# A change to a kernel

A Trainium2 kernel in raw Bass. Each change is traced through the code before it is run; then its result is given, and at the end why.

## The inputs

From the reference program:

~~~python
D_MODEL = 1024
BATCH = 1
SEQ = 2048
DEPTH = 1
DEC_BATCH = 1
DEC_SEQ = 64
PAST_LEN = 1024
CHUNK = 64
A_HEADS = 6
A_HEAD_DIM = 64
A_WIDTH = A_HEADS * A_HEAD_DIM
A_PAST_CHUNKS = 8
A_PAST_ROWS = A_PAST_CHUNKS * CHUNK
A_BAND = A_PAST_ROWS + CHUNK
A_REL_MIN = -(CHUNK - 1)
A_REL_MAX = 128
A_REL_SIZE = A_REL_MAX - A_REL_MIN + 1
ATT_SCALE = A_HEAD_DIM ** -0.5
B_HEADS = 6
B_HEAD_DIM = 64
B_WIDTH = B_HEADS * B_HEAD_DIM
B_GROUPS = 2
B_HPG = B_HEADS // B_GROUPS
B_STATE = 128
B_CONV = 4
B_CONV_DIM = B_WIDTH + 2 * B_GROUPS * B_STATE
SSD_CHUNK = 128
C_GROUPS = 4
C_GROUP_DIM = 64
C_WIDTH = C_GROUPS * C_GROUP_DIM
C_CHUNK = 128
D_MIX = A_WIDTH + B_WIDTH + C_WIDTH
IN_SIZES = (A_WIDTH, A_WIDTH, A_WIDTH, B_WIDTH, B_CONV_DIM, B_HEADS, C_WIDTH, C_WIDTH)
N_IN = 3 * A_WIDTH + B_WIDTH + B_CONV_DIM + B_HEADS + 2 * C_WIDTH
D_FF = 2816
FFN_CONV = 3
DN_ALPHA = (2 * DEPTH) ** 0.25
DN_BETA = (8 * DEPTH) ** -0.25
LN_EPS = 1e-5
RMS_EPS = 1e-5
~~~

The reference program's inputs, by name, type and shape:

~~~text
x_prompt: float32 [1, 2048, 1024]
x_sample: float32 [1, 64, 1024]
cache_attn_k: float32 [1, 1, 512, 6, 64]
cache_attn_v: float32 [1, 1, 512, 6, 64]
state_ssm: float32 [1, 1, 6, 64, 128]
state_ssm_conv: float32 [1, 1, 3, 896]
state_ffn_conv: float32 [1, 1, 2, 5632]
ln_in_g: float32 [1024]
ln_in_b: float32 [1024]
w_in: float32 [1, 1024, 2950]
attn_rel_bias: float32 [1, 6, 192]
ssm_conv_w: float32 [1, 4, 896]
ssm_conv_b: float32 [1, 896]
ssm_dt_bias: float32 [1, 6]
ssm_a_log: float32 [1, 6]
ssm_d: float32 [1, 6]
gmlp_w: float32 [1, 4, 128, 128]
gmlp_b: float32 [1, 4, 128]
mix_norm_g: float32 [1, 1024]
w_out: float32 [1, 1024, 1024]
ln1_g: float32 [1, 1024]
ln1_b: float32 [1, 1024]
ffn_w_in: float32 [1, 1024, 5632]
ffn_conv_w: float32 [1, 3, 5632]
ffn_conv_b: float32 [1, 5632]
ffn_w_out: float32 [1, 2816, 1024]
ln2_g: float32 [1, 1024]
ln2_b: float32 [1, 1024]
~~~

## The kernel

This version passes the check below. Parts that the changes do not touch are left out, as marked.

~~~python
from contextlib import ExitStack
import concourse.bass as bass
from concourse import mybir
F32 = mybir.dt.float32
F32R = mybir.dt.float32r
ALU = mybir.AluOpType
ACT = mybir.ActivationFunctionType
P = 128
D = 1024
KD = D // P
SEQ = 2048
NSMP = 64
# ... lines 13 to 24 left out
KF = DFF // P
# ... lines 26 to 33 left out
def wait_if(eng, sem, value):
    if not isinstance(value, int) or value > 0:
        eng.wait_ge(sem, value)
def alone(eng):
    eng.nop(nofuse=True)
# ... lines 39 to 44 left out
class Place:
    def __init__(self, nc, ctx, stage):
        self.nc, self.ctx, self.stage = nc, ctx, stage
    def sb(self, name, shape, dt=F32):
        return self.ctx.enter_context(self.nc.sbuf_tensor(f"{self.stage}_{name}", shape, dt))
    def here(self):
        return -(-self.nc.sbuf_base // 32) * 32
    def over(self, name, at, shape, dt=F32):
        return self.nc.alloc_sbuf_tensor_at(f"{self.stage}_{name}", shape, dt, offset=at)
    def ps(self, name, shape):
        return self.ctx.enter_context(self.nc.psum_tensor(f"{self.stage}_{name}", shape, F32))
    def sem(self, name):
        return self.nc.alloc_semaphore(f"{self.stage}_{name}")
# ... lines 58 to 68 left out
def project_rows(nc, d):
    with nc.cleanup_on_exit(), ExitStack() as ctx:
# ... lines 71 to 73 left out
        NW = 1024 + HEADS + CW
        w_raw = m.sb("w_raw", [P, KD, NW])
        w_hi, w_lo = m.sb("w_hi", [P, KD, NW], F32R), m.sb("w_lo", [P, KD, NW], F32R)
# ... lines 77 to 87 left out
        w_loaded = [m.sem(f"w_loaded{k}") for k in range(KD)]
        w_hi_done, w_lo_done = m.sem("w_hi_done"), m.sem("w_lo_done")
# ... lines 90 to 99 left out
        def half(t):
# ... lines 101 to 109 left out
        with nc.Block() as block:
# ... lines 111 to 150 left out
                def step(t, p, i):
                    if not isinstance(t, int) or t + 2 <= NT:
                        pool.wait_ge(xg_done, t + 1)
                        alone(pool)
                        load_x(t + 2, p)
# ... lines 156 to 243 left out
                def step(t, p, i):
                    n = n_rows(t)
                    if not isinstance(t, int) or t + 1 <= NT:
                        lo(t + 1, 1 - p)
                    if not isinstance(t, int) or t + 2 <= NT:
                        norm(t + 2, p, i + 1)
                    dve.wait_ge(y_done, t + 1)
                    dve.wait_ge(act_out_done, t + 1)
                    if not (isinstance(t, int) and t < 2):
                        dve.wait_ge(y_stored[p], 64 * i)
                    dve.tensor_copy(v_out[:n, p, :], ps_y[:n, p, 0, 0:AW])
                    dve.tensor_copy(dt_out[:n, p, :HEADS], ps_y[:n, p, 2, 0:HEADS]).then_inc(vdt_done, 1)
                tiles(dve, step)
            @block.tensor
            def _(pe):
                pe.wait_ge(ident_done, 1)
                def turn(t, p):
# ... lines 261 to 293 left out
def project_features(nc, d):
    with nc.cleanup_on_exit(), ExitStack() as ctx:
# ... lines 296 to 301 left out
        W = 2 * AW + XBC
        w_raw = m.sb("w_raw", [P, 4, W])
        w_hi, w_lo = m.sb("w_hi", [P, KD, W], F32R), m.sb("w_lo", [P, KD, W], F32R)
# ... lines 305 to 313 left out
        w_loaded = [m.sem(f"w_loaded{k}") for k in range(4)]
        w_hi_done, w_lo_done = m.sem("w_hi_done"), m.sem("w_lo_done")
# ... lines 316 to 346 left out
        with nc.Block() as block:
            @block.sync
            def _(sp):
                for k in range(KD):
                    if k in (1, 3):
                        ks = half_features(k // 2)
# ... lines 353 to 359 left out
                def step(g, p, i):
                    n = width(g)
                    for j in range(NQK):
                        sp.wait_ge(qk_lo_done, NQK * g + j + 1)
                        alone(sp)
                        rows = slice(j * P, (j + 1) * P)
                        sp.dma_start(d["qk_hi"][rows, gcols(g)], qk_hi[:, j % 2, :n].bitcast(F32)).then_inc(qk_stored[j % 2], 16)
                        sp.dma_start(d["qk_lo"][rows, gcols(g)], qk_lo[:, j % 2, :n].bitcast(F32)).then_inc(qk_stored[j % 2], 16)
                    for j in range(NXBC):
                        sp.wait_ge(silu_done, NXBC * g + j + 1)
                        alone(sp)
                        sp.dma_start(d["xbc_t"][:, j, gcols(g)], conv_out[:, j % 2, :n]).then_inc(xbc_stored[j % 2], 16)
# ... lines 372 to 405 left out
                def step(g, p, i):
                    if not isinstance(g, int) or g + 2 <= NG:
                        pool.wait_ge(xt_lo_done, g + 2)
                        alone(pool)
                        load_xt(g + 2, p)
# ... lines 411 to 417 left out
            def _(act):
                for k in range(KD):
                    act.wait_ge(w_loaded[k % 4], 32 * (k // 4 + 1))
                    act.copy(w_hi[:, k, :], w_raw[:, k % 4, :]).then_inc(w_hi_done, 1)
                    if k in (0, 3):
                        ks = half_features(k // 3)
                        act.wait_ge(first_xt_loaded[k // 3], 16)
                        act.copy(xt_hi[:, 0, ks, :], xt[:, 0, ks, :]).then_inc(xt_hi_done, 1)
                def split_hi(g, p, i):
                    n = width(g)
                    act.wait_ge(xt_loaded[p], 16 * (i + p))
                    wait_if(act, y_done, NM * (g - 1))
                    act.copy(xt_hi[:, p, :, :n], xt[:, p, :, :n]).then_inc(xt_hi_done, 1)
# ... lines 431 to 462 left out
            def _(dve):
                for k in range(KD):
# ... lines 465 to 467 left out
                    if k in (0, 3):
                        ks = half_features(k // 3)
# ... lines 470 to 472 left out
                def split_lo(g, p):
                    n = width(g)
                    dve.wait_ge(xt_hi_done, g + 2)
                    dve.tensor_tensor(xt_lo[:, p, :, :n], xt[:, p, :, :n], xt_hi[:, p, :, :n].bitcast(F32),
                                      ALU.subtract).then_inc(xt_lo_done, 1)
# ... lines 478 to 566 left out
def attention(nc, d):
    with nc.cleanup_on_exit(), ExitStack() as ctx:
# ... lines 569 to 589 left out
        s_done, biased, ntop_done, exp_done = m.sem("s_done"), m.sem("biased"), m.sem("ntop_done"), m.sem("exp_done")
# ... lines 591 to 597 left out
        def tiles(eng, step, before_last=None):
# ... lines 599 to 610 left out
        def heads(eng, step, before_last=None):
            def tile_step(before, cur, after, p):
                for h in range(HEADS):
                    prev = (cur, p, h - 1) if h else (before, 1 - p, HEADS - 1) if before else None
                    nxt, nxt2 = [(cur, p, x) if x < HEADS else (after, 1 - p, x - HEADS) if after else None
# ... lines 616 to 618 left out
        def tile_count(b, p, each, ahead=0):
            return each * (b.t // 2 + ahead) if isinstance(b.t, int) else each // 2 * (b.t - p) + each * ahead
        with nc.Block() as block:
# ... lines 622 to 639 left out
                def step(before, cur, after, p):
                    if after is not None:
                        wait_if(sp, s_done, HEADS * cur.t)
                        alone(sp) if not isinstance(cur.t, int) else None
                        load(after, 1 - p)
# ... lines 645 to 673 left out
                def step(before, cur, after, p):
                    if before is not None:
                        store_o(before, 1 - p)
# ... lines 677 to 728 left out
                def step(prev, cur, nxt, nxt2):
                    if nxt2:
                        add_bias(nxt2)
                    take_rest(cur)
                    if prev:
                        normalise(prev)
# ... lines 735 to 767 left out
                def step(prev, cur, nxt, nxt2):
                    if nxt:
                        exp(nxt)
                    take_pt(cur)
# ... lines 772 to 777 left out
            def _(pe):
# ... lines 779 to 803 left out
                def turn(x):
# ... lines 805 to 835 left out
                def step(prev, cur, nxt, nxt2):
                    if nxt2:
                        score(nxt2)
                    turn(cur)
                    if prev:
                        out(prev)
# ... lines 842 to 864 left out
def ssd_and_gmlp(nc, d):
    with nc.cleanup_on_exit(), ExitStack() as ctx:
# ... lines 867 to 915 left out
        with nc.Block() as block:
# ... lines 917 to 933 left out
                def step(t, b, p, i):
                    n = n_rows(t)
                    sp.wait_ge(oc_done, t + 1)
                    alone(sp)
                    sp.dma_start(d["mixed"][tile_rows(t), 2 * AW:], oc[:n, p, :]).then_inc(o_stored[p], 16)
                    sp.wait_ge(ob_done, t + 1)
                    alone(sp)
                    sp.dma_start(d["mixed"][tile_rows(t), AW:2 * AW], ob[:n, p, :]).then_inc(o_stored[p], 16)
                    if not isinstance(t, int) or t + 4 <= NT:
                        load(t + 4, b)
# ... lines 944 to 978 left out
                def step(t, b, p, i):
                    if not isinstance(t, int) or t + 1 <= NT:
                        scale(t + 1, 1 - p)
                    back(t, b, p, i)
# ... lines 983 to 1009 left out
                def step(t, b, p, i):
                    if not isinstance(t, int) or t + 1 <= NT:
                        front(t + 1, 1 - p)
# ... lines 1013 to 1017 left out
            def _(dve):
# ... lines 1019 to 1061 left out
                def differences(t, p):
# ... lines 1063 to 1192 left out
def mix_out(nc, d):
    with nc.cleanup_on_exit(), ExitStack() as ctx:
        m = Place(nc, ctx, "mo")
        segs = [(0, AW), (AW, AW), (2 * AW, CW)]
        w_raw = m.sb("w_raw", [P, KD, D])
        w_hi, w_lo = m.sb("w_hi", [P, KD, D], F32R), m.sb("w_lo", [P, KD, D], F32R)
# ... lines 1199 to 1207 left out
        w_loaded = [m.sem(f"w_loaded{k}") for k in range(KD)]
        w_hi_done, w_lo_done, vec_loaded, g_mix_loaded = m.sem("w_hi_done"), m.sem("w_lo_done"), m.sem("vec_loaded"), m.sem("g_mix_loaded")
# ... lines 1210 to 1212 left out
        m_turned, m_hi_done, m_lo_done, mm_done = m.sem("m_turned"), m.sem("m_hi_done"), m.sem("m_lo_done"), m.sem("mm_done")
# ... lines 1214 to 1231 left out
        with nc.Block() as block:
# ... lines 1233 to 1252 left out
                def step(t, p, i):
                    if exists(t, 2):
                        load_mx(t + 2, p)
                    if exists(t, 2):
                        load_x(t + 2, p)
# ... lines 1258 to 1275 left out
                def step(t, p, i):
                    n = n_rows(t)
                    if not (isinstance(t, int) and t == NT):
                        pool.wait_ge(y_done, t + 1)
                        alone(pool)
                        pool.dma_start(d["x1_rows"][tile_rows(t), :], y[:n, p, :]).then_inc(y_stored[p], 16)
                    if not (isinstance(t, int) and t == 0):
                        store_yt(t - 1, 1 - p)
# ... lines 1284 to 1319 left out
                def step(t, p, i):
                    n = n_rows(t)
                    if exists(t, 1):
                        hi_m(t + 1, 1 - p)
                    if exists(t, 2):
                        squares(t + 2, p, i + 1)
                    act.wait_ge(var_done, t + 1)
                    act.activation(sd[:n, 1:2], sd[:n, 0:1], ACT.Sqrt).then_inc(sd_done, 1)
                    if not (isinstance(t, int) and t == 0):
                        take_yt(t - 1, 1 - p, i - 1 + p)
# ... lines 1330 to 1332 left out
            def _(dve):
# ... lines 1334 to 1363 left out
                def step(t, p, i):
# ... lines 1365 to 1384 left out
                    dve.tensor_scalar(sd[:n, 0:1], mv[:n, 1:2], EPS, None, ALU.add).then_inc(var_done, 1)
# ... lines 1386 to 1390 left out
                    dve.scalar_tensor_tensor(out=y[:n, p, :], in0=y[:n, p, :], scalar=mv[:n, 0:1], in1=g_ln[:n, :],
                                             op0=ALU.subtract, op1=ALU.mult).then_inc(gain_done, 1)
                    dve.wait_ge(gain_done, t + 1)
                    dve.scalar_tensor_tensor(out=y[:n, p, :], in0=y[:n, p, :], scalar=rs[:n, :], in1=b_ln[:n, :],
                                             op0=ALU.mult, op1=ALU.add).then_inc(y_done, 1)
                tiles(dve, step)
            @block.tensor
            def _(pe):
# ... lines 1399 to 1414 left out
                def step(t, p, i):
# ... lines 1416 to 1425 left out
                    if first:
                        for k in range(KD):
                            if k == 6:
                                turn_m(1, 1)
                            pe.wait_ge(w_lo_done, k + 1)
# ... lines 1431 to 1436 left out
                    last.then_inc(mm_done, 1)
# ... lines 1438 to 1441 left out
def ffn_up(nc, d):
    with nc.cleanup_on_exit(), ExitStack() as ctx:
        m = Place(nc, ctx, "fu")
        H = 2
        NQ = 3
        PW = 704
        KH = KD // 2
        WX = 356
        MT = 2 * KF
        NU = NQ * KF
        LASTP = SEQ - 2 * PW - 354
        GAP = H + LASTP
        SMP = GAP + H
        ORDER = (1, 2, 6, 5, 7, 3, 4)
# ... lines 1456 to 1468 stand in the diff
        vecs, states = m.sb("vecs", [P, 6, MT]), m.sb("states", [P, 4, MT])
# ... lines 1470 to 1476 left out
        xb_zeroed, rest_loaded = m.sem("xb_zeroed"), m.sem("rest_loaded")
# ... lines 1478 to 1483 stand in the diff
                                                              m.sem("gate_done"), m.sem("h_done"))
# ... lines 1485 to 1487 left out
        def width(q):
            return 354 if q == NQ - 1 else 352
        def units(eng, body):
            for q in range(NQ):
# ... lines 1492 to 1498 left out
        def is_first(q, j):
            return q == 0 and isinstance(j, int) and j == 0
        def before(q, j):
            return (q - 1, KF - 1) if isinstance(j, int) and j == 0 else (q, j - 1)
        def ahead(q, j, n):
            if isinstance(j, int) and j + n >= KF:
                return (q + 1, j + n - KF) if q + 1 < NQ else None
# ... lines 1506 to 1511 stand in the diff
            return (a[:, :, m_:m_ + 1] if isinstance(m_, int) else a[:, :, bass.ds(m_, 1)]).rearrange("p a b -> p (a b)")
        with nc.Block() as block:
            @block.sync
            def _(sp):
                def load_raw(q, j, p):
                    for half in range(2):
                        at = j * P + half * DFF
                        cols = slice(at, at + P) if isinstance(at, int) else bass.ds(at, P)
                        sp.dma_start(w_raw[:, p, half], d["ffn_w_in"][:, cols].rearrange("(k p) c -> p k c", p=P)).then_inc(raw_loaded[p], 16)
                def x_block(slot, ks, g, q, done):
                    r = PW * q + 352 * g + (2 if g and q == NQ - 1 else 0)
                    if g and q == NQ - 1:
                        sp.dma_start(xb[:, slot, :, 0:GAP], d["x1t"][:, ks, r - H:SEQ]).then_inc(done, 16)
                        sp.dma_start(xb[:, slot, :, SMP:SMP + NSMP], d["x1t"][:, ks, SEQ:ROWS]).then_inc(done, 16)
                    elif r == 0:
                        sp.dma_start(xb[:, slot, :, H:H + 352], d["x1t"][:, ks, 0:352]).then_inc(done, 16)
                    else:
                        sp.dma_start(xb[:, slot, :, 0:H + width(q)], d["x1t"][:, ks, r - H:r + width(q)]).then_inc(done, 16)
                def load_x(q):
                    lo_k, hi_k = slice(0, KH), slice(KH, KD)
# ... lines 1532 to 1542 left out
                load_raw(0, 1, 1)
                def store_h(q, j):
                    u = KF * q + j
                    k = slice(j, j + 1) if isinstance(j, int) else bass.ds(j, 1)
# ... lines 1547 to 1549 left out
                    alone(sp)
                    if q < NQ - 1:
                        sp.dma_start(d["h_t"][:, k, r0 + n:r0 + 2 * n].rearrange("p a c -> p (a c)"), val1[:, :n]).then_inc(h_stored[1], 16)
                    else:
                        sp.dma_start(d["h_t"][:, k, r0 + n:SEQ].rearrange("p a c -> p (a c)"), val1[:, :LASTP]).then_inc(h_stored[1], 16)
                        sp.dma_start(d["h_t"][:, k, SEQ:ROWS].rearrange("p a c -> p (a c)"), val1[:, GAP:GAP + NSMP]).then_inc(h_stored[1], 16)
# ... lines 1556 to 1576 stand in the diff
                sp.dma_start(d["prompt_ffn_conv"].rearrange("c (m p) -> (c m) p", p=P), states_t[:, 0, :]).then_inc(states_stored, 16)
                sp.dma_start(d["sample_ffn_conv"].rearrange("c (m p) -> (c m) p", p=P), states_t[:, 1, :]).then_inc(states_stored, 16)
                sp.wait_ge(states_stored, 32)
            def loaded_x(q):
                return 16 * (q + 1), (32 * (q + 1) if q < NQ - 1 else 32 * q + 64)
            def differences(eng, q):
                n = H + width(q)
                b11, b21, b12, b22 = (xb[:, s, :, :n] for s in (X_B11, X_B21, X_T1, X_B22))
                t1, t2, t3, t4 = (xb[:, s, :, :n] for s in (X_T1, X_T2, X_T3, X_T4))
                def t3_step():
# ... lines 1587 to 1589 left out
                    eng.wait_ge(xb_zeroed, 2 if q == NQ - 1 else 1)
                    if q:
                        eng.wait_ge(x_lo_done, 7 * q)
                    eng.tensor_tensor(t3, b22, b12, ALU.subtract).then_inc(t_done, 1)
                def t1_step():
                    eng.wait_ge(t_done, 4 * q + 1)
                    eng.tensor_tensor(t1, b12, b11, ALU.subtract).then_inc(t_done, 1)
                def t2_step():
                    eng.wait_ge(t_done, 4 * q + 2)
                    eng.tensor_tensor(t2, b22, t1, ALU.subtract).then_inc(t_done, 1)
                def t4_step():
                    eng.wait_ge(t_done, 4 * q + 3)
                    eng.tensor_tensor(t4, b21, t2, ALU.subtract).then_inc(t_done, 1)
                return t3_step, t1_step, t2_step, t4_step
            @block.gpsimd
# ... lines 1605 to 1624 stand in the diff
                    pool.wait_ge(conv_done, 4 * u + 3)
                    pool.wait_ge(gate_done, 2 * u + 2)
# ... lines 1627 to 1662 stand in the diff
                        act.copy(w_hi[:, p, W_A22], w_raw[:, p, 1, KH:]).then_inc(w_hi_done, 1)
                def split_x_hi(q, slot):
                    n = H + width(q)
                    if slot < 2:
                        act.wait_ge(xb_loaded[slot], 16 * (q + 1))
                        act.wait_ge(xb_zeroed, 1)
                    else:
                        act.wait_ge(t_done, 4 * q + {X_T2: 3, X_T1: 2, X_T3: 1, X_B22: 1, X_T4: 4}[slot])
                    if q:
                        act.wait_ge(mm_done, 7 * (KF * q - 1) + slot + 1)
                    act.copy(x_hi[:, slot, :, :n], xb[:, slot, :, :n]).then_inc(x_hi_done, 1)
                def tap0(q, j, which, out, src):
                    n = width(q)
                    mt = j + KF * (which in (1, 3))
                    alone(act)
                    act.activation(out, src[:, 0:n], ACT.Identity, bias=one(vecs[:, 3, :], mt), scale=one(vecs[:, 0, :], mt)).then_inc(tap0_done, 1)
                def tap0_c21(q, j):
                    u = KF * q + j
                    act.wait_ge(mm_done, 7 * u + 7)
# ... lines 1682 to 1686 left out
                def silu_c12(q, j):
                    u = KF * q + j
# ... lines 1689 to 1704 stand in the diff
                act.wait_ge(vec_done, 1)
                def body(q, j, p):
# ... lines 1707 to 1709 left out
                    nxt = ahead(q, j, 1)
                    turn = isinstance(j, int) and j == KF - 1 and q + 1 < NQ
                    if not is_first(q, j):
                        parity_of[0] = 1 - p
                        tap0_c21(*before(q, j))
                    act.wait_ge(mm_done, 7 * u + 1)
                    act.copy(p1[:, :w], ps_a[:, p, :w]).then_inc(copy_done, 1)
                    if not is_first(q, j):
# ... lines 1718 to 1725 stand in the diff
                        split_x_hi(q + 1, 1)
                    act.wait_ge(add_done, 3 * u + 1)
                    wait_if(act, h_done, 2 * (u - 2) + 2)
# ... lines 1729 to 1742 stand in the diff
                    wait_if(act, h_stored[1], stored1(u, q))
                    if q == NQ - 1:
# ... lines 1745 to 1752 stand in the diff
                    if q == NQ - 1:
                        act.wait_ge(gap_done, 2 * (u - KF * q) + 2)
                        keep_states(c12, j)
                    tap0(q, j, 0, gate1[:, :n], c12)
                    if turn:
                        split_x_hi(q + 1, 5)
                        split_x_hi(q + 1, 6)
                def keep_states(src, mt):
                    for e in range(2):
                        at = GAP - 2 + e
                        both = states[:, e:4:2, mt:mt + 1] if isinstance(mt, int) else states[:, e:4:2, bass.ds(mt, 1)]
                        last = act.copy(both.rearrange("p a b -> p (a b)"), src[:, at:SMP + NSMP:SMP + NSMP - GAP])
# ... lines 1765 to 1767 left out
                tap0_c21(NQ - 1, KF - 1)
                silu_c12(NQ - 1, KF - 1)
                act.wait_ge(states_turned, 1)
                act.copy(states_t[:, 0, :], ps_v[0:2 * MT, 0:P]).then_inc(states_done, 1)
# ... lines 1772 to 1783 stand in the diff
                        dve.tensor_tensor(w_lo[:, p, s], w_sum[:, p, s], w_hi[:, p, s].bitcast(F32),
                                          ALU.subtract).then_inc(w_lo_done, 1)
                    else:
                        dve.tensor_tensor(w_lo[:, p, W_A22], w_raw[:, p, 1, KH:], w_hi[:, p, W_A22].bitcast(F32),
                                          ALU.subtract).then_inc(w_lo_done, 1)
                def split_x_lo(q, slot):
                    n = H + width(q)
                    dve.wait_ge(x_hi_done, 7 * q + slot + 1)
                    dve.tensor_tensor(x_lo[:, slot, :, :n], xb[:, slot, :, :n], x_hi[:, slot, :, :n].bitcast(F32),
                                      ALU.subtract).then_inc(x_lo_done, 1)
                def taps(q, j, order, out, src):
# ... lines 1795 to 1798 left out
                    dve.scalar_tensor_tensor(out=out, in0=src[:, 1:1 + n], scalar=one(vecs[:, 1, :], mt), in1=out, op0=ALU.mult,
                                             op1=ALU.add).then_inc(tap1_done, 1)
                    dve.wait_ge(tap1_done, 4 * u + order)
# ... lines 1802 to 1820 stand in the diff
                    u = KF * q + j
                    dve.wait_ge(add_done, 3 * u + order)
                    dve.tensor_copy(dst[:, GAP:SMP], two(vecs[:, 4:6, :], mt)).then_inc(gap_done, 1)
                def body(q, j, p):
# ... lines 1825 to 1827 left out
                    nxt = ahead(q, j, 1)
                    turn = isinstance(j, int) and j == KF - 1 and q + 1 < NQ
                    if not is_first(q, j):
                        b = before(q, j)
# ... lines 1832 to 1848 stand in the diff
                    if q == NQ - 1:
# ... lines 1850 to 1864 stand in the diff
                units(dve, body)
                taps(NQ - 1, KF - 1, 3, gate1[:, :width(NQ - 1)], c12)
                taps(NQ - 1, KF - 1, 4, val0[:, :width(NQ - 1)], ps_a[:, 1])
            @block.tensor
            def _(pe):
# ... lines 1870 to 1873 left out
                last.then_inc(vec_turned, 1)
                pe.wait_ge(vec_done, 1)
# ... lines 1876 to 1881 stand in the diff
                    for k in range(KH):
                        wh, wl, xh, xl = w_hi[:, p, slot, k, :], w_lo[:, p, slot, k, :], x_hi[:, slot, k, :n], x_lo[:, slot, k, :n]
                        pe.matmul(out, wh, xh, start=first and k == 0, stop=False, skip_group_check=True)
                        pe.matmul(out, wh, xl, start=False, stop=False, skip_group_check=True)
                        last = pe.matmul(out, wl, xh, start=False, stop=k == KH - 1, skip_group_check=True)
# ... lines 1887 to 1907 stand in the diff
                pe.wait_ge(state_done, 2 * KF)
# ... lines 1909 to 1912 left out
def ffn_down(nc, d):
    with nc.cleanup_on_exit(), ExitStack() as ctx:
# ... lines 1915 to 1918 left out
        w_hi, w_lo = m.sb("w_hi", [P, KF, D], F32R), m.sb("w_lo", [P, KF, D], F32R)
        h_raw = m.sb("h_raw", [P, RING, PK, P])
        h_hi, h_lo = m.sb("h_hi", [P, RING, PK, P], F32R), m.sb("h_lo", [P, RING, PK, P], F32R)
        NRAW = 4
# ... lines 1923 to 1926 left out
        w_loaded = [m.sem(f"w_loaded{k}") for k in range(NRAW)]
        w_hi_done, w_lo_done, vec_loaded = m.sem("w_hi_done"), m.sem("w_lo_done"), m.sem("vec_loaded")
# ... lines 1929 to 1960 left out
        with nc.Block() as block:
            @block.sync
            def _(sp):
                def load_w(k):
                    if k >= NRAW:
                        sp.wait_ge(w_hi_done, k - NRAW + 1)
                        sp.wait_ge(w_lo_done, k - NRAW + 1)
                    sp.dma_start(raw[:, k % NRAW, :], d["ffn_w_out"][k * P:(k + 1) * P, :]).then_inc(w_loaded[k % NRAW], 16)
                def load_piece(t, c):
# ... lines 1970 to 1972 left out
                    sp.dma_start(h_raw[:, x.slot, :, :x.n], d["h_t"][:, PK * c:PK * (c + 1), tile_rows(t)]).then_inc(h_loaded[x.slot], 16)
# ... lines 1974 to 1987 left out
                def step(t, p, i):
                    for c in range(NPC):
                        load_piece(t, c)
                        if c == 8:
                            sp.wait_ge(y_stored[p], 16 * i)
                            alone(sp)
                            load_x(t, p)
# ... lines 1995 to 2006 left out
                def step(t, p, i):
                    store(t - 1, 1 - p)
# ... lines 2009 to 2024 left out
                def step(t, p, i):
                    for c in range(NPC):
                        hi(Piece(t, c))
                        if c == 1 and is_tile(t, 2):
                            root(0)
                        if c == 4:
                            root(t - 1)
# ... lines 2032 to 2077 left out
                def step(t, p, i):
                    for c in range(NPC):
                        lo(Piece(t, c))
                        if is_tile(t, 2) and c == 0:
                            norm(0, 0, 0)
                        if is_tile(t, 2) and c == 1:
                            finish(0, 0)
                        if c == 2:
                            norm(t - 1, 1 - p, i - 1 + p)
                        if c == 5:
                            finish(t - 1, 1 - p)
# ... lines 2089 to 2105 left out
                def step(t, p, i):
                    if not (isinstance(t, int) and t < 4):
                        pe.wait_ge(sum_done, t - 1)
                    for c in range(NPC):
                        multiply(Piece(t, c), p)
# ... lines 2111 to 2140 left out
    d.update({name: nc.dram_tensor(name, shape, dt, kind="Internal").ap() for name, shape, dt in SCRATCH})
# ... lines 2142 to 2153 left out
~~~

## The check

Each version is built for the chip and then run in the instruction-level simulator with its race detector on. The run must end, and the outputs must be finite and agree with the reference within bounds. A version can fail by a data race, a semaphore race, a deadlock, NaN or inf, wrong values, a read of memory that it has not written, or a refusal by the build. The simulator fills memory that was never written with NaN and refuses most reads of bytes that still belong to an earlier tile.

## Change 1, to the kernel above

~~~diff
--- before.py
+++ after.py
@@ -1456,13 +1456,16 @@
         SLOT = {p: i for i, p in enumerate(ORDER)}
         X_B11, X_B21, X_T2, X_T1, X_T3, X_B22, X_T4 = range(7)
         W_A11, W_A12, W_S2, W_S1, W_S3, W_S4, W_A22 = range(7)
+        CHUNK_OF = (0, 0, 1, 1, 2, 2, 3)
+        CHUNKS = [slice(W_A11, W_A12 + 1), slice(W_S2, W_S1 + 1), slice(W_S3, W_S4 + 1), slice(W_A22, W_A22 + 1)]
         xb = m.sb("xb", [P, 7, KH, WX])
         x_hi, x_lo = m.sb("x_hi", [P, 7, KH, WX], F32R), m.sb("x_lo", [P, 7, KH, WX], F32R)
         w_raw = m.sb("w_raw", [P, 2, 2, KD, P])
-        w_hi = m.sb("w_hi", [P, 2, 7, KH, P], F32R)
-        w_lo_at = m.here()
-        w_lo = m.sb("w_lo", [P, 2, 7, KH, P], F32R)
-        w_sum = m.over("w_sum", w_lo_at, [P, 2, 7, KH, P])
+        w_at = m.here()
+        w = m.sb("w", [P, 2, 7, 2, KH, P], F32R)
+        w_hi, w_lo = w[:, :, :, 0], w[:, :, :, 1]
+        w_sum = m.over("w_sum", w_at, [P, 2, 7, 2, KH, P])[:, :, :, 1]
+        w_split = nc.dram_tensor("fu_w_split", (KF, 7, P, 2 * KH * P), F32, kind="Internal").ap()
         part = m.sb("part", [P, 3, WX])
         c = m.sb("c", [P, 3, WX])
         gate0, gate1, val0, val1 = (m.sb("gate0", [P, 2, 354]), m.sb("gate1", [P, 354]), m.sb("val0", [P, 354]), m.sb("val1", [P, 354]))
@@ -1478,6 +1481,8 @@
         xb_loaded = [m.sem("xb_loaded0"), m.sem("xb_loaded1")]
         t_done, x_hi_done, x_lo_done = m.sem("t_done"), m.sem("x_hi_done"), m.sem("x_lo_done")
         raw_loaded = [m.sem("raw_loaded0"), m.sem("raw_loaded1")]
+        w_stored = [m.sem("w_stored0"), m.sem("w_stored1")]
+        w_loaded = [[m.sem(f"w_loaded{p}_{i}") for i in range(7)] for p in range(2)]
         s_done, w_hi_done, w_lo_done = m.sem("s_done"), m.sem("w_hi_done"), m.sem("w_lo_done")
         mm_done, copy_done, add_done, gap_done = m.sem("mm_done"), m.sem("copy_done"), m.sem("add_done"), m.sem("gap_done")
         tap0_done, tap1_done, conv_done, gate_done, h_done = (m.sem("tap0_done"), m.sem("tap1_done"), m.sem("conv_done"),
@@ -1506,6 +1511,10 @@
             return (q, j + n)
         def stored1(u, q):
             return 16 * u if q < NQ - 1 else 32 * u - 16 * KF * (NQ - 1)
+        def raws(j, p):
+            return 16 * (j - p) + 32
+        def stores(j, p):
+            return 32 * (j - p)
         def one(a, m_):
             return a[:, m_:m_ + 1] if isinstance(m_, int) else a[:, bass.ds(m_, 1)]
         def two(a, m_):
@@ -1556,21 +1565,45 @@
                     sp.wait_ge(h_done, 2 * u + 2)
                     alone(sp)
                     sp.dma_start(d["h_t"][:, k, r0:r0 + n].rearrange("p a c -> p (a c)"), val0[:, :n]).then_inc(h_stored[0], 16)
+                def split_rows(j, slots):
+                    k = slice(j, j + 1) if isinstance(j, int) else bass.ds(j, 1)
+                    return w_split[k, slots].rearrange("a s p c -> p (a s) c")
+                def store_w(j, p, chunk):
+                    sp.wait_ge(w_lo_done, 4 * j + chunk + 1)
+                    alone(sp)
+                    s = CHUNKS[chunk]
+                    sp.dma_start(split_rows(j, s), w[:, p, s].bitcast(F32).rearrange("p s h k c -> p s (h k c)")).then_inc(w_stored[p], 16)
+                def load_w(q, j, p, slot):
+                    sp.wait_ge(mm_done, 7 * (KF * q + j - 2) + slot + 1)
+                    alone(sp)
+                    sp.dma_start(w[:, p, slot:slot + 1].bitcast(F32).rearrange("p s h k c -> p s (h k c)"),
+                                 split_rows(j, slice(slot, slot + 1))).then_inc(w_loaded[p][slot], 16)
+                for chunk in range(4):
+                    store_w(0, 0, chunk)
                 def body(q, j, p):
-                    u = KF * q + j
-                    nxt = ahead(q, j, 2)
-                    if nxt:
-                        sp.wait_ge(w_lo_done, 4 * u + 4)
-                        sp.wait_ge(s_done, 4 * u + 4)
+                    nxt2 = ahead(q, j, 2)
+                    last_two = isinstance(j, int) and j >= KF - 2
+                    if q == 0 and not last_two:
+                        sp.wait_ge(w_lo_done, 4 * j + 4)
+                        sp.wait_ge(s_done, 4 * j + 4)
                         alone(sp)
-                        load_raw(*nxt, p)
-                    if not is_first(q, j):
-                        store_h(*before(q, j))
+                        load_raw(*nxt2, p)
+                    if q == 0 and last_two:
+                        sp.wait_ge(w_stored[p], 64 * (KF // 2))
+                    for i in range(7):
+                        if i == (2 if q else 0) and not is_first(q, j):
+                            store_h(*before(q, j))
+                        if q == 0 and i < 4 and not (isinstance(j, int) and j == KF - 1):
+                            store_w(j + 1, 1 - p, i)
+                        if nxt2 and nxt2[0] >= 1:
+                            load_w(*nxt2, p, i)
                     if isinstance(j, int) and j == 1 and q + 1 < NQ:
                         sp.wait_ge(x_lo_done, 7 * (q + 1))
                         load_x(q + 1)
                 units(sp, body)
                 store_h(NQ - 1, KF - 1)
+                for p in range(2):
+                    sp.wait_ge(w_stored[p], 64 * (KF // 2))
                 sp.wait_ge(h_stored[0], 16 * NU)
                 sp.wait_ge(h_stored[1], stored1(NU, NQ - 1))
                 sp.wait_ge(states_done, 2)
@@ -1605,20 +1638,6 @@
             def _(pool):
                 pool.memset(xb[:, X_B11:X_B21 + 1, :, 0:H], 0.0).then_inc(xb_zeroed, 1)
                 make_identity(pool, ident, zero_done, ident_done)
-                def sums(q, j, p, steps):
-                    u = KF * q + j
-                    a11, a12, a21, a22 = (w_raw[:, p, half, ks, :] for half in range(2) for ks in (slice(0, KH), slice(KH, KD)))
-                    s1, s2, s3, s4 = (w_sum[:, p, s] for s in (W_S1, W_S2, W_S3, W_S4))
-                    if 0 in steps:
-                        pool.wait_ge(raw_loaded[p], 32 * ((KF // 2) * q + (j - p) // 2 + 1) if isinstance(j, int) else (KF * q + j - p) * 16 + 32)
-                        wait_if(pool, mm_done, 7 * (u - 1))
-                        pool.tensor_tensor(s1, a21, a22, ALU.add).then_inc(s_done, 1)
-                        pool.wait_ge(s_done, 4 * u + 1)
-                        pool.tensor_tensor(s2, s1, a11, ALU.subtract).then_inc(s_done, 1)
-                        pool.wait_ge(s_done, 4 * u + 2)
-                        pool.tensor_tensor(s4, a12, s2, ALU.subtract).then_inc(s_done, 1)
-                    if 1 in steps:
-                        pool.tensor_tensor(s3, a11, a21, ALU.subtract).then_inc(s_done, 1)
                 def products_h(q, j, p):
                     u = KF * q + j
                     n = width(q)
@@ -1627,36 +1646,28 @@
                     pool.tensor_tensor(val1[:, :n], val1[:, :n], gate1[:, :n], ALU.mult).then_inc(h_done, 1)
                     pool.wait_ge(conv_done, 4 * u + 4)
                     pool.tensor_tensor(val0[:, :n], val0[:, :n], gate0[:, p, :n], ALU.mult).then_inc(h_done, 1)
-                sums(0, 0, 0, (0, 1))
                 def body(q, j, p):
-                    nxt = ahead(q, j, 1)
-                    if nxt:
-                        sums(*nxt, 1 - p, (0,))
                     if not is_first(q, j):
                         products_h(*before(q, j), 1 - p)
-                    if nxt:
-                        sums(*nxt, 1 - p, (1,))
-                    if isinstance(j, int) and j == KF - 2 and q + 1 < NQ:
-                        if q + 1 == NQ - 1:
-                            pool.wait_ge(x_lo_done, 7 * (q + 1))
-                            pool.memset(xb[:, X_T1, :, GAP:SMP], 0.0)
-                            pool.memset(xb[:, X_T1, :, SMP + NSMP:], 0.0)
-                            pool.memset(xb[:, X_B22, :, GAP:SMP], 0.0)
-                            pool.memset(xb[:, X_B22, :, SMP + NSMP:], 0.0).then_inc(xb_zeroed, 1)
-                        for step in differences(pool, q + 1):
-                            step()
+                    if isinstance(j, int) and j == KF - 2 and q + 2 == NQ:
+                        pool.wait_ge(x_lo_done, 7 * (q + 1))
+                        pool.memset(xb[:, X_T1, :, GAP:SMP], 0.0)
+                        pool.memset(xb[:, X_T1, :, SMP + NSMP:], 0.0)
+                        pool.memset(xb[:, X_B22, :, GAP:SMP], 0.0)
+                        pool.memset(xb[:, X_B22, :, SMP + NSMP:], 0.0).then_inc(xb_zeroed, 1)
                 units(pool, body)
                 products_h(NQ - 1, KF - 1, 1)
             @block.scalar
             def _(act):
-                def split_hi(q, j, p, chunk):
-                    u = KF * q + j
+                def split_hi(j, p, chunk):
                     if chunk == 0:
-                        act.wait_ge(raw_loaded[p], 32 * ((KF // 2) * q + (j - p) // 2 + 1) if isinstance(j, int) else (KF * q + j - p) * 16 + 32)
-                        wait_if(act, mm_done, 7 * (u - 1))
-                        act.copy(w_hi[:, p, W_A11:W_A12 + 1].rearrange("p a k c -> p (a k) c"), w_raw[:, p, 0]).then_inc(w_hi_done, 1)
+                        act.wait_ge(raw_loaded[p], raws(j, p))
+                        wait_if(act, mm_done, 7 * (j - 1))
+                        if not (isinstance(j, int) and j < 2):
+                            act.wait_ge(w_stored[p], stores(j, p))
+                        act.copy(w_hi[:, p, W_A11:W_A12 + 1], w_raw[:, p, 0].rearrange("p (a k) c -> p a k c", a=2)).then_inc(w_hi_done, 1)
                     elif chunk < 3:
-                        act.wait_ge(s_done, 4 * u + 2 + chunk)
+                        act.wait_ge(s_done, 4 * j + 2 + chunk)
                         s = slice(W_S2, W_S1 + 1) if chunk == 1 else slice(W_S3, W_S4 + 1)
                         act.copy(w_hi[:, p, s], w_sum[:, p, s]).then_inc(w_hi_done, 1)
                     else:
@@ -1689,16 +1700,16 @@
                     n = width(q)
                     act.wait_ge(conv_done, 4 * u + 3)
                     act.activation(gate1[:, :n], gate1[:, :n], ACT.Silu).then_inc(gate_done, 1)
-                split_hi(0, 0, 0, 0)
+                split_hi(0, 0, 0)
                 for slot in range(2):
                     split_x_hi(0, slot)
-                split_hi(0, 0, 0, 1)
+                split_hi(0, 0, 1)
                 split_x_hi(0, 2)
                 split_x_hi(0, 3)
-                split_hi(0, 0, 0, 2)
+                split_hi(0, 0, 2)
                 split_x_hi(0, 4)
                 split_x_hi(0, 5)
-                split_hi(0, 0, 0, 3)
+                split_hi(0, 0, 3)
                 split_x_hi(0, 6)
                 act.wait_ge(vec_turned, 1)
                 act.copy(vecs[:].rearrange("p a b -> p (a b)"), ps_v[:, 0:6 * MT]).then_inc(vec_done, 1)
@@ -1718,8 +1729,8 @@
                         silu_c12(*before(q, j))
                     if turn:
                         split_x_hi(q + 1, 0)
-                    if nxt:
-                        split_hi(*nxt, 1 - p, 0)
+                    if nxt and nxt[0] == 0:
+                        split_hi(nxt[1], 1 - p, 0)
                     act.wait_ge(mm_done, 7 * u + 3)
                     act.copy(u2[:, :w], ps_a[:, p, :w]).then_inc(copy_done, 1)
                     if turn:
@@ -1729,14 +1740,14 @@
                     tap0(q, j, 0, gate0[:, p, :n], c11)
                     act.wait_ge(mm_done, 7 * u + 4)
                     act.copy(p5[:, :w], ps_c[:, p, :w]).then_inc(copy_done, 1)
-                    if nxt:
-                        split_hi(*nxt, 1 - p, 1)
+                    if nxt and nxt[0] == 0:
+                        split_hi(nxt[1], 1 - p, 1)
                     if turn:
                         split_x_hi(q + 1, 2)
                     act.wait_ge(conv_done, 4 * u + 1)
                     act.activation(gate0[:, p, :n], gate0[:, p, :n], ACT.Silu).then_inc(gate_done, 1)
-                    if nxt:
-                        split_hi(*nxt, 1 - p, 2)
+                    if nxt and nxt[0] == 0:
+                        split_hi(nxt[1], 1 - p, 2)
                     if turn:
                         split_x_hi(q + 1, 3)
                     act.wait_ge(add_done, 3 * u + 2)
@@ -1745,8 +1756,8 @@
                         act.wait_ge(gap_done, 2 * (u - KF * q) + 1)
                         keep_states(c22, j + KF)
                     tap0(q, j, 1, val1[:, :n], c22)
-                    if nxt:
-                        split_hi(*nxt, 1 - p, 3)
+                    if nxt and nxt[0] == 0:
+                        split_hi(nxt[1], 1 - p, 3)
                     if turn:
                         split_x_hi(q + 1, 4)
                     act.wait_ge(add_done, 3 * u + 3)
@@ -1772,12 +1783,26 @@
                 act.copy(states_t[:, 1, :], ps_v[0:2 * MT, P:2 * P]).then_inc(states_done, 1)
             @block.vector
             def _(dve):
-                def split_lo(q, j, p, chunk):
-                    u = KF * q + j
-                    dve.wait_ge(w_hi_done, 4 * u + chunk + 1)
+                def sums(j, p, steps):
+                    a11, a12, a21, a22 = (w_raw[:, p, half, ks, :] for half in range(2) for ks in (slice(0, KH), slice(KH, KD)))
+                    s1, s2, s3, s4 = (w_sum[:, p, s] for s in (W_S1, W_S2, W_S3, W_S4))
+                    if 0 in steps:
+                        dve.wait_ge(raw_loaded[p], raws(j, p))
+                        wait_if(dve, mm_done, 7 * (j - 1))
+                        if not (isinstance(j, int) and j < 2):
+                            dve.wait_ge(w_stored[p], stores(j, p))
+                        dve.tensor_tensor(s1, a21, a22, ALU.add).then_inc(s_done, 1)
+                        dve.wait_ge(s_done, 4 * j + 1)
+                        dve.tensor_tensor(s2, s1, a11, ALU.subtract).then_inc(s_done, 1)
+                        dve.wait_ge(s_done, 4 * j + 2)
+                        dve.tensor_tensor(s4, a12, s2, ALU.subtract).then_inc(s_done, 1)
+                    if 1 in steps:
+                        dve.tensor_tensor(s3, a11, a21, ALU.subtract).then_inc(s_done, 1)
+                def split_lo(j, p, chunk):
+                    dve.wait_ge(w_hi_done, 4 * j + chunk + 1)
                     if chunk == 0:
-                        dve.tensor_tensor(w_lo[:, p, W_A11:W_A12 + 1].rearrange("p a k c -> p (a k) c"), w_raw[:, p, 0],
-                                          w_hi[:, p, W_A11:W_A12 + 1].bitcast(F32).rearrange("p a k c -> p (a k) c"),
+                        dve.tensor_tensor(w_lo[:, p, W_A11:W_A12 + 1], w_raw[:, p, 0].rearrange("p (a k) c -> p a k c", a=2),
+                                          w_hi[:, p, W_A11:W_A12 + 1].bitcast(F32),
                                           ALU.subtract).then_inc(w_lo_done, 1)
                     elif chunk < 3:
                         s = slice(W_S2, W_S1 + 1) if chunk == 1 else slice(W_S3, W_S4 + 1)
@@ -1802,19 +1827,21 @@
                     dve.scalar_tensor_tensor(out=out, in0=src[:, 2:2 + n], scalar=one(vecs[:, 2, :], mt), in1=out, op0=ALU.mult,
                                              op1=ALU.add).then_inc(conv_done, 1)
                 steps = differences(dve, 0)
-                split_lo(0, 0, 0, 0)
+                sums(0, 0, (0,))
+                split_lo(0, 0, 0)
                 split_x_lo(0, 0)
                 split_x_lo(0, 1)
                 for step in steps[0:3]:
                     step()
-                split_lo(0, 0, 0, 1)
+                split_lo(0, 0, 1)
+                sums(0, 0, (1,))
                 split_x_lo(0, 2)
                 steps[3]()
                 split_x_lo(0, 3)
-                split_lo(0, 0, 0, 2)
+                split_lo(0, 0, 2)
                 split_x_lo(0, 4)
                 split_x_lo(0, 5)
-                split_lo(0, 0, 0, 3)
+                split_lo(0, 0, 3)
                 split_x_lo(0, 6)
                 dve.wait_ge(vec_done, 1)
                 def sample_state(q, j, order, dst, mt):
@@ -1832,17 +1859,27 @@
                         nb = width(b[0])
                         taps(*b, 3, gate1[:, :nb], c12)
                         taps(*b, 4, val0[:, :nb], ps_a[:, 1 - p])
-                    if nxt:
-                        split_lo(*nxt, 1 - p, 0)
+                    if turn:
+                        for step in differences(dve, q + 1)[2:]:
+                            step()
+                    if isinstance(j, int) and j == KF - 2 and q + 1 < NQ:
+                        for step in differences(dve, q + 1)[:2]:
+                            step()
+                    split = nxt and nxt[0] == 0
+                    if split:
+                        sums(nxt[1], 1 - p, (0,))
+                        split_lo(nxt[1], 1 - p, 0)
                     dve.wait_ge(mm_done, 7 * u + 2)
                     dve.wait_ge(copy_done, 3 * u + 1)
                     dve.tensor_tensor(c11[:, :w], p1[:, :w], ps_b[:, p, :w], ALU.add).then_inc(add_done, 1)
                     if turn:
                         split_x_lo(q + 1, 0)
                         split_x_lo(q + 1, 1)
+                    if split:
+                        sums(nxt[1], 1 - p, (1,))
                     taps(q, j, 1, gate0[:, p, :n], c11)
-                    if nxt:
-                        split_lo(*nxt, 1 - p, 1)
+                    if split:
+                        split_lo(nxt[1], 1 - p, 1)
                     dve.wait_ge(mm_done, 7 * u + 5)
                     dve.wait_ge(copy_done, 3 * u + 3)
                     dve.tensor_tensor(c22[:, :w], p5[:, :w], ps_a[:, p, :w], ALU.add).then_inc(add_done, 1)
@@ -1850,15 +1887,15 @@
                         sample_state(q, j, 2, c22, j + KF)
                     if turn:
                         split_x_lo(q + 1, 2)
-                    if nxt:
-                        split_lo(*nxt, 1 - p, 2)
+                    if split:
+                        split_lo(nxt[1], 1 - p, 2)
                     dve.wait_ge(mm_done, 7 * u + 6)
                     dve.tensor_tensor(c12[:, :w], u2[:, :w], ps_c[:, p, :w], ALU.add).then_inc(add_done, 1)
                     if q == NQ - 1:
                         sample_state(q, j, 3, c12, j)
                     taps(q, j, 2, val1[:, :n], c22)
-                    if nxt:
-                        split_lo(*nxt, 1 - p, 3)
+                    if split:
+                        split_lo(nxt[1], 1 - p, 3)
                     if turn:
                         for slot in range(3, 7):
                             split_x_lo(q + 1, slot)
@@ -1876,6 +1913,10 @@
                 def product(q, j, p, which, bank, first):
                     slot = SLOT[which]
                     n = H + width(q)
+                    if q == 0:
+                        pe.wait_ge(w_lo_done, 4 * j + CHUNK_OF[slot] + 1)
+                    else:
+                        pe.wait_ge(w_loaded[p][slot], 8 * (KF * (q - 1) + j - p) + 16)
                     if isinstance(j, int) and j == 0:
                         pe.wait_ge(x_lo_done, 7 * q + slot + 1)
                     out = bank[:, p, :n]
@@ -1887,21 +1928,17 @@
                     last.then_inc(mm_done, 1)
                 def body(q, j, p):
                     u = KF * q + j
-                    pe.wait_ge(w_lo_done, 4 * u + 1)
                     wait_if(pe, conv_done, 4 * (u - 2) + 4)
                     product(q, j, p, 1, ps_a, True)
                     wait_if(pe, add_done, 3 * (u - 2) + 1)
                     product(q, j, p, 2, ps_b, True)
-                    pe.wait_ge(w_lo_done, 4 * u + 2)
                     pe.wait_ge(copy_done, 3 * u + 1)
                     product(q, j, p, 6, ps_a, False)
                     product(q, j, p, 5, ps_c, True)
-                    pe.wait_ge(w_lo_done, 4 * u + 3)
                     pe.wait_ge(copy_done, 3 * u + 2)
                     product(q, j, p, 7, ps_a, False)
                     pe.wait_ge(copy_done, 3 * u + 3)
                     product(q, j, p, 3, ps_c, False)
-                    pe.wait_ge(w_lo_done, 4 * u + 4)
                     pe.wait_ge(add_done, 3 * u + 2)
                     product(q, j, p, 4, ps_a, False)
                 units(pe, body)
~~~

### Trace

1. The hunks in order:
- Allocation: `w_hi` and `w_lo` become halves of one `w` [P,2,7,2,KH,P]. `w_sum` overlays the lo half. A DRAM scratch `w_split` is new.
- Semaphores: `w_stored[2]` and `w_loaded[2][7]` are new, with helpers `raws` and `stores`.
- SP: `store_w` and `load_w` are added, and `load_raw` runs only for q=0. `store_h` moves inside a 7-trip loop.
- Pool: `sums` and `differences` are removed; the memsets stay.
- ACT: `split_hi` runs only for q=0 units.
- DVE: takes `sums` and the x differences for later q. Weight splits run only for q=0.
- PE: a per-slot wait in `product` replaces the four `w_lo_done` waits.

2. Space. The old pair is 2·(2·7·4·128·4) = 57,344 bytes. The new `w` is 2·7·2·4·128·4 = 57,344. There is no growth, and `w_sum` has the same shape at `w_at`, so its `[:, :, :, 1]` names the bytes of `w_lo`. The name `w` recurs in `p1[:, :w]`. That is a width in the bodies, set where lines are left out. A local assignment would not disturb `store_w`, which sits in another function.

3. Operand shapes. `w_hi[:, p, W_A11:W_A12+1]` is [P,2,4,128] with slot step 1024, and `w_raw[:, p, 0]` is regrouped to [P,2,4,128]. That is three free dims, which fits the 3-D patterns of a tensor_tensor. All inputs start at partition 0, so there is no quadrant mismatch. For the store, `(h k c)` is 1024 contiguous words. In DRAM, `"a s p c -> p (a s) c"` merges a size-1 `a` whose step is not 2 slots. `h_t[...]"p a c -> p (a c)"` does the same size-1 merge with a partial `c`, so the form is accepted. Both DMA sides are F32, so there is no cast, and SP may issue them.

4. Is every byte of a stored chunk written? Chunks 0..3 cover slots {0,1},{2,3},{4,5},{6}. SP waits `w_lo_done >= 4j+chunk+1`. DVE made that count after `w_hi_done >= 4j+chunk+1`, so the hi half is ordered too. `CHUNK_OF` gives the same grouping for PE. ORDER (1,2,6,5,7,3,4) equals the issue order in PE's body, so `mm_done = 7u+slot+1` names that slot's product.

5. Prologue, DVE against ACT. DVE: sums give s_done 3, split_lo 0, x_lo 0 and 1, t3, t1, t2, split_lo 1, sums gives s_done 4, x_lo 2, t4, x_lo 3, split_lo 2, x_lo 4 and 5, split_lo 3, x_lo 6. ACT: hi 0, x_hi 0 and 1, hi 1 (s_done 3, already made), x_hi 2 (t_done 3, made), x_hi 3 (2), hi 2 (s_done 4, made before DVE waits on x_lo 2), x_hi 4 and 5, hi 3, x_hi 6 (t_done 4). Each threshold is reached without DVE waiting on a later ACT item. SP's four `store_w(0,0,·)` come after `load_raw(0,1,1)` is issued.

6. Reuse of `w[:, p]` in q=0. For j=2, p=0: `stores` = 64, and unit 0 stored 4·16 = 64. For j=11, p=1: 320 = 5 units·64 (1,3,5,7,9). For j=21: 640 = 10 units. The store of j itself cannot add early, since it waits for `w_lo_done` that follows this wait. Both ACT (hi) and DVE (sums) take this wait and `mm_done >= 7(j-1)`, which covers unit j-2. `raws(20,0)` = 352 = 11·32. The full count is needed for landed data, per the Trainium skill's DMA page, and each wait is a full count.

7. Does DVE body j in q=0 cycle with ACT? DVE: taps 3 and 4 of the previous unit, sums(j+1), split_lo 0. ACT reaches hi 0 after `silu_c12`, whose `conv_done` was already made. Next DVE does c11, sums (1,), taps 1, split_lo 1. ACT's hi 1 follows `tap0` (add_done 3u+1, made) and p5 (mm 7u+4). ACT's `conv_done 4u+1` is met by taps 1, and hi 2 needs s_done 4(j+1)+4, made. Then c22 and split_lo 2, c12, taps 2, split_lo 3. ACT's tap0 for val1 waits add_done 3u+2, made by c22. There is no cycle.

8. Could SP's stores block ACT's `h_stored[1] >= 16u`? `store_h(u-1)` is at i=0 of body u in q=0. It follows `w_lo_done 4u+4`, made in DVE body u-1, and all of SP body u-1, whose last `store_w` wait is the same count. At DVE body u-1, ACT's hi 3 needs `store_h(u-2)`, issued at SP body u-1 before its stores. That closes.

9. The q boundary. Body (0,20): SP waits `w_stored[0] >= 704`. Stores 0,2,..,20 are 11 units, the last issued in body 19. Body (0,21): `w_stored[1] >= 704`, with unit 21 stored in body 20. `load_w(1,0,0,slot)` waits mm_done 140+slot+1, the product of unit 20 in that slot. So the PE reads, the SBUF reads of the store, and the DRAM writes are all finished before the load. `load_w(1,1,1,·)` uses parity 1 data, waited in body 21. Later loads keep parity.

10. PE's wait for loads: q=1, j=0: 16. q=1, j=21, p=1: 8·20+16 = 176, the 11th load. q=2, j=0: 8·22+16 = 192, the 12th. q=2, j=20: 8·42+16 = 352, the 22nd. A later load to a slot waits for this unit's mm_done, so it cannot fill the count. One semaphore per slot also meets the skill's warning about two DMAs in flight on one count.

11. Does `store_h` at i==2 for q≥1 block? It comes after mm_done 7u+1 and 7u+2. Products 1 and 2 of unit u need `conv_done 4(u-2)+4`, `add_done 3(u-2)+1` and weights loaded in SP body u-2. None needs h of u-1 stored. The last loads of body u wait mm_done 7u+7, and PE's product 4 needs add_done 3u+2 and the copies, made by DVE and ACT before the val1 tap's store wait matters. `store_h(u-1)` is already issued by then. It is live. In q=2, j=20 and 21, `nxt2` is None and only `store_h` runs.

12. Differences moved to DVE. At j=20, `[:2]` is t3 and t1; at j=21, `[2:]` is t2 and t4. Counts 4q+1, +2, +3 match. t3 waits `x_lo_done 7q`, so no old split still reads xb. The load wait lies in lines 1587 to 1589, left out and unchanged. For q=2, `xb_zeroed >= 2` orders Pool's memsets, which no longer share an engine with t3. Can that wait stall for ever? Pool reaches them after `products_h(1,19)`, needing conv_done from the taps earlier in DVE body 20, and gate_done from ACT's `silu_c12`, which needs only those taps and PE's first product. It closes.

13. ACT's x_hi at the turn: slot 2 needs t_done 3 and slot 6 needs 4, both made near the start of DVE body 21. DVE's x_lo 0 and 1 wait for x_hi made after mm 7u+1 and the u2 copy. Besides its per-slot weight wait, PE's product 6 asks only copy_done 3u+1. It is live. `load_x(q+1)` at j==1 waits x_lo_done 7(q+1), past the last read of xb.

14. End of block: both `w_stored` counts are waited for, and every load is consumed by PE. `w_split` is read only at rows 0..21, all stored. `load_raw` reaches j = 21 at most. Sixteen more semaphores are added to a stage whose full list is left out; the skill gives 256 per core, and nothing printed suggests exhaustion. The dynamic waits on SP use expressions of the kind already present.

15. Weighing. No fault was found. The riskiest new access is the reload of `w[:, p, slot]` from `w_split`. It is closed by `sp.wait_ge(w_stored[p], 64 * (KF // 2))` together with `mm_done, 7 * (KF * q + j - 2) + slot + 1`, and on the PE side by `w_loaded[p][slot]`. What remains is the builder's handling of the DMA into F32R storage through a bitcast, and register use in SP's longer loop. The forecast is a pass.

Verdict before the run: it passes the check (chance of passing: 84 in 100).

### Result

The version passed the check. It also gave the right result on a Trainium2 chip.

## Why change 1 passed

A near version deadlocked:

~~~text
DeadlockException: Deadlock detected!
simulate(): machine quiescent with 8 timeline(s) still parked — deadlock:
  Core 0: DVE waits for ACT, ACT waits for SP, SP waits for DVE.
  The program has branches, so an instruction said to be still to come may never run.
  Core 0: DVE is stuck at I-13515 (TensorScalarPtr, kernel.py:1824): fu_tap0_done (Sem137) is 5 and must be >= 6. ACT I-12415 (Activation, kernel.py:1689) would add 1, but comes 1 instruction after I-12414, where ACT is stuck; 66 more instructions would add to it.
[cut]
~~~

From that version to this one:

~~~diff
--- before.py
+++ after.py
@@ -1592,10 +1592,10 @@
                         sp.wait_ge(w_stored[p], 64 * (KF // 2))
                     for i in range(7):
+                        if i == (2 if q else 0) and not is_first(q, j):
+                            store_h(*before(q, j))
                         if q == 0 and i < 4 and not (isinstance(j, int) and j == KF - 1):
                             store_w(j + 1, 1 - p, i)
                         if nxt2 and nxt2[0] >= 1:
                             load_w(*nxt2, p, i)
-                        if i == 3 and not is_first(q, j):
-                            store_h(*before(q, j))
                     if isinstance(j, int) and j == 1 and q + 1 < NQ:
                         sp.wait_ge(x_lo_done, 7 * (q + 1))
~~~

The new split stores make SP wait on DVE inside each unit of q=0 but the last, and the easiest thing to break is where `store_h` stands among them. ACT's `tap0(q, j, 1, val1[:, :n], c22)` stands behind `wait_if(act, h_stored[1], stored1(u, q))`, which is 16u in q=0. DVE issues `split_lo(nxt[1], 1 - p, 3)` only after `taps(q, j, 2, val1[:, :n], c22)`, and that split gives the count `store_w(j + 1, 1 - p, 3)` waits for.

In the near version `store_h` came after that `store_w`. At u=1, SP waits for `w_lo_done` 12 before storing h of unit 0, and ACT waits for `h_stored[1]` 16. DVE waits for `fu_tap0_done` 6, which is 4u+2, and has 5: four from unit 0 and gate0 of unit 1. The message gives this ring of DVE, ACT and SP. It does not name the semaphores of ACT and SP, so those two are likely, read from the code.

Here `if i == (2 if q else 0) and not is_first(q, j):` puts `store_h` before all four stores. Ahead of it in body 1 stand only `w_lo_done` 8 and `s_done` 8, both made in DVE body 0. The deciding rule comes from the code: a queue that must release another engine may not first wait for what that engine's release produces.

The trace in hindsight. The forecast was right. Step 8 decided it: it placed `store_h(u-1)` at i=0, ahead of the stores, and matched it to ACT's 16u wait. Steps 7, 9 and 11 close other waits. Step 12 rested on the left-out load wait, step 2 on an unseen width `w`, step 14 on a semaphore list not printed. The result settles the semaphore total and the bitcast DMA into F32R storage. It also settles SP's longer loop, in the build and on the chip.

To carry over. When waits for new stores are added to a queue that also stores a buffer another engine is waiting to reuse, check at the first unit with reuse that the old store comes before any wait fed by work behind that reuse.
